# Combine stage between the first MoE and the attention projections: pair sum moved into an accumulating DMA, gate rows kept resident, prologue and steady loop rescheduled

A Trainium2 kernel in Tile, reviewed for correctness before it was run.

## The reference

~~~python
import math
import jax, jax.numpy as jnp
from jax import lax
import numpy as np
D_MODEL = 1024
BATCH = 1
SEQ = 1024
DEPTH = 2
GRID_W = 64
CTX_LEN = 256
N_MIXERS = 2
EPS = 1e-6
D_RNN = 1024
RG_BLOCKS = 8
RG_BLOCK = D_RNN // RG_BLOCKS
CONV_W = 4
CONV_LEFT = 2
RG_C = 8.0
DA_HEADS = 8
DA_HEAD_DIM = D_MODEL // DA_HEADS // 2
ROPE_THETA = 10000.0
Q_BLOCK = 128
N_EXPERTS = 32
N_GROUPS = 4
EXPERTS_PER_GROUP = N_EXPERTS // N_GROUPS
TOP_K = 2
D_EXPERT = 512
MOE_BLOCK = 128
kernel_name = 'hybrid_rglru_diffattn_groupmoe_block'
def rms_norm(x, g):
    xf = x.astype(jnp.float32)
    y = xf * lax.rsqrt(jnp.mean(xf * xf, axis=-1, keepdims=True) + EPS)
    return y.astype(x.dtype) * g
def modulate(h, shift, scale):
    return h * (1.0 + scale) + shift
def adaln_chunks(cond, w_mod, b_mod):
    return jnp.split(jax.nn.silu(cond) @ w_mod + b_mod, 6, axis=-1)
def centred_dwconv(x, w, b):
    T = x.shape[1]
    xp = jnp.pad(x, ((0, 0), (CONV_LEFT, CONV_W - 1 - CONV_LEFT), (0, 0)))
    y = xp[:, 0:T] * w[0]
    for k in range(1, CONV_W):
        y = y + xp[:, k:k + T] * w[k]
    return y + b
def rglru_coeffs(u, wa, ba, wi, bi, lam):
    B_, T, _ = u.shape
    ur = u.reshape(B_, T, RG_BLOCKS, RG_BLOCK)
    r = jax.nn.sigmoid(jnp.einsum('btnk,nkj->btnj', ur, wa).reshape(B_, T, D_RNN) + ba)
    i = jax.nn.sigmoid(jnp.einsum('btnk,nkj->btnj', ur, wi).reshape(B_, T, D_RNN) + bi)
    log_a = -RG_C * r.astype(jnp.float32) * jax.nn.softplus(-lam.astype(jnp.float32))
    a = jnp.exp(log_a)
    b = jnp.sqrt(-jnp.expm1(2.0 * log_a)) * (i * u).astype(jnp.float32)
    return a, b
def _combine(left, right):
    a1, b1 = left
    a2, b2 = right
    return a1 * a2, a2 * b1 + b2
def linear_scan(a, b, h0, reverse):
    A, H = lax.associative_scan(_combine, (a, b), axis=1, reverse=reverse)
    if h0 is None:
        return H
    return H + A * h0[:, None, :]
def rglru_mixer(hx, hc, w_in, conv_w, conv_b, ga_w, ga_b, gx_w, gx_b, lam, w_out, need_ctx):
    def branches(h):
        y, u = jnp.split(h @ w_in, 2, axis=-1)
        return jax.nn.gelu(y), centred_dwconv(u, conv_w, conv_b)
    yx, ux = branches(hx)
    yc, uc = branches(hc)
    hs_x = None
    hs_c = None
    for d in range(2):
        rev = d == 1
        a_c, b_c = rglru_coeffs(uc, ga_w[d], ga_b[d], gx_w[d], gx_b[d], lam[d])
        h_c = linear_scan(a_c, b_c, None, rev)
        h0 = h_c[:, 0] if rev else h_c[:, -1]
        a_x, b_x = rglru_coeffs(ux, ga_w[d], ga_b[d], gx_w[d], gx_b[d], lam[d])
        h_x = linear_scan(a_x, b_x, h0, rev)
        hs_x = h_x if hs_x is None else hs_x + h_x
        hs_c = h_c if hs_c is None else hs_c + h_c
    out_x = (hs_x.astype(hx.dtype) * yx) @ w_out
    out_c = (hs_c.astype(hc.dtype) * yc) @ w_out if need_ctx else None
    return out_x, out_c
def rope_tables(n_tokens):
    n_rows = n_tokens // GRID_W
    row = jnp.repeat(jnp.arange(n_rows), GRID_W).astype(jnp.float32)
    col = jnp.tile(jnp.arange(GRID_W), n_rows).astype(jnp.float32)
    n_freq = DA_HEAD_DIM // 4
    inv = 1.0 / (ROPE_THETA ** (jnp.arange(n_freq, dtype=jnp.float32) / n_freq))
    ang = jnp.stack([row, col], axis=-1)[:, :, None] * inv
    ang = jnp.broadcast_to(ang[:, :, None, :], (n_tokens, 2, 2, n_freq)).reshape(n_tokens, DA_HEAD_DIM)
    return jnp.cos(ang), jnp.sin(ang)
def apply_rope(x, cos, sin):
    xr = x.reshape(x.shape[:-1] + (2, 2, DA_HEAD_DIM // 4))
    rot = jnp.concatenate([-xr[..., 1:2, :], xr[..., 0:1, :]], axis=-2).reshape(x.shape)
    c = cos[:, None, None, :].astype(x.dtype)
    s = sin[:, None, None, :].astype(x.dtype)
    return x * c + rot * s
def diff_softmax_attend(q, k, v, lam, subln_g, lambda_init):
    s = jnp.einsum('bhiqd,bhikd->bhiqk', q, k).astype(jnp.float32)
    p = jax.nn.softmax(s, axis=-1)
    w = p[:, :, 0] - lam * p[:, :, 1]
    o = jnp.einsum('bhqk,bhkv->bhqv', w.astype(v.dtype), v)
    return rms_norm(o, subln_g) * (1.0 - lambda_init)
def diff_attn_mixer(hx, hc, w_qkv, lam_vecs, subln_g, w_o, lambda_init, need_ctx):
    B_, S, _ = hx.shape
    C = hc.shape[1]
    def project(h):
        T = h.shape[1]
        q, k, v = jnp.split(h @ w_qkv, 3, axis=-1)
        return (q.reshape(B_, T, DA_HEADS, 2, DA_HEAD_DIM),
                k.reshape(B_, T, DA_HEADS, 2, DA_HEAD_DIM),
                v.reshape(B_, T, DA_HEADS, 2 * DA_HEAD_DIM))
    qx, kx, vx = project(hx)
    qc, kc, vc = project(hc)
    cos, sin = rope_tables(S)
    qx = apply_rope(qx, cos, sin)
    kx = apply_rope(kx, cos, sin)
    scale = DA_HEAD_DIM ** -0.5
    qk_heads = lambda t: jnp.transpose(t, (0, 2, 3, 1, 4))
    v_heads = lambda t: jnp.transpose(t, (0, 2, 1, 3))
    lf = lam_vecs.astype(jnp.float32)
    lam = jnp.exp(jnp.sum(lf[0] * lf[1])) - jnp.exp(jnp.sum(lf[2] * lf[3])) + lambda_init
    kc_h = qk_heads(kc)
    vc_h = v_heads(vc)
    k_all = jnp.concatenate([qk_heads(kx), kc_h], axis=3)
    v_all = jnp.concatenate([v_heads(vx), vc_h], axis=2)
    qx_h = qk_heads(qx) * scale
    nb = S // Q_BLOCK
    q_blocks = jnp.moveaxis(qx_h.reshape(B_, DA_HEADS, 2, nb, Q_BLOCK, DA_HEAD_DIM), 3, 0)
    o = lax.map(lambda qb: diff_softmax_attend(qb, k_all, v_all, lam, subln_g, lambda_init), q_blocks)
    o = jnp.transpose(o, (1, 0, 3, 2, 4)).reshape(B_, S, D_MODEL)
    out_x = o @ w_o
    out_c = None
    if need_ctx:
        oc = diff_softmax_attend(qk_heads(qc) * scale, kc_h, vc_h, lam, subln_g, lambda_init)
        out_c = jnp.transpose(oc, (0, 2, 1, 3)).reshape(B_, C, D_MODEL) @ w_o
    return out_x, out_c
def moe_ffn(h, router_w, router_bias, w_gate, w_up, w_down):
    N, D = h.shape
    s = jax.nn.sigmoid((h @ router_w).astype(jnp.float32))
    s_sel = s + router_bias.astype(jnp.float32)
    grp_score = lax.top_k(s_sel.reshape(N, N_GROUPS, EXPERTS_PER_GROUP), 2)[0].sum(-1)
    grp = jnp.argmax(grp_score, axis=-1)
    in_grp = (jnp.arange(N_EXPERTS) // EXPERTS_PER_GROUP)[None, :] == grp[:, None]
    _, idx = lax.top_k(jnp.where(in_grp, s_sel, -jnp.inf), TOP_K)
    wts = jnp.take_along_axis(s, idx, axis=-1)
    wts = wts / jnp.sum(wts, axis=-1, keepdims=True)
    e_flat = idx.reshape(-1)
    t_flat = jnp.repeat(jnp.arange(N), TOP_K)
    w_flat = wts.reshape(-1)
    order = jnp.argsort(e_flat)
    e_s, t_s, w_s = e_flat[order], t_flat[order], w_flat[order]
    counts = jnp.bincount(e_flat, length=N_EXPERTS)
    starts = jnp.cumsum(counts) - counts
    padded = ((counts + MOE_BLOCK - 1) // MOE_BLOCK) * MOE_BLOCK
    p_ends = jnp.cumsum(padded)
    p_starts = p_ends - padded
    dest = p_starts[e_s] + jnp.arange(N * TOP_K) - starts[e_s]
    n_blocks = -(-(N * TOP_K) // MOE_BLOCK) + N_EXPERTS
    P = n_blocks * MOE_BLOCK
    buf_tok = jnp.zeros((P,), jnp.int32).at[dest].set(t_s.astype(jnp.int32))
    buf_w = jnp.zeros((P,), jnp.float32).at[dest].set(w_s)
    blk_exp = jnp.minimum(jnp.searchsorted(p_ends, jnp.arange(n_blocks) * MOE_BLOCK, side='right'), N_EXPERTS - 1)
    xb = h[buf_tok].reshape(n_blocks, MOE_BLOCK, D)
    def expert_block(args):
        xblk, e = args
        return (jax.nn.silu(xblk @ w_gate[e]) * (xblk @ w_up[e])) @ w_down[e]
    yb = lax.map(expert_block, (xb, blk_exp)).reshape(P, D)
    return jnp.zeros_like(h).at[buf_tok].add(yb * buf_w[:, None].astype(yb.dtype))
def setup_inputs(seed: int = 0) -> dict:
    key = jax.random.key(seed)
    ks = iter(jax.random.split(key, 40))
    f32 = jnp.float32
    nrm = lambda shape, sc: jax.random.normal(next(ks), shape, f32) * sc
    n_rg = (DEPTH + N_MIXERS - 1) // N_MIXERS
    n_da = DEPTH // N_MIXERS
    D = D_MODEL
    a8 = jax.random.uniform(next(ks), (n_rg, 2, D_RNN), f32, 0.9, 0.999)
    p = a8 ** (1.0 / RG_C)
    rg_lambda = jnp.log(p) - jnp.log1p(-p)
    return {
        'x': nrm((BATCH, SEQ, D), 1.0),
        'c': nrm((BATCH, D), 1.0),
        'ctx': nrm((BATCH, CTX_LEN, D), 1.0),
        'c_ctx': nrm((D,), 1.0),
        'w_mod': nrm((DEPTH, D, 6 * D), 0.5 * D ** -0.5),
        'b_mod': nrm((DEPTH, 6 * D), 0.02),
        'norm1_g': 1.0 + nrm((DEPTH, D), 0.05),
        'norm2_g': 1.0 + nrm((DEPTH, D), 0.05),
        'rg_w_in': nrm((n_rg, D, 2 * D_RNN), D ** -0.5),
        'rg_conv_w': nrm((n_rg, CONV_W, D_RNN), CONV_W ** -0.5),
        'rg_conv_b': nrm((n_rg, D_RNN), 0.02),
        'rg_gate_a_w': nrm((n_rg, 2, RG_BLOCKS, RG_BLOCK, RG_BLOCK), RG_BLOCK ** -0.5),
        'rg_gate_a_b': nrm((n_rg, 2, D_RNN), 0.02),
        'rg_gate_x_w': nrm((n_rg, 2, RG_BLOCKS, RG_BLOCK, RG_BLOCK), RG_BLOCK ** -0.5),
        'rg_gate_x_b': nrm((n_rg, 2, D_RNN), 0.02),
        'rg_lambda': rg_lambda,
        'rg_w_out': nrm((n_rg, D_RNN, D), D_RNN ** -0.5),
        'da_w_qkv': nrm((n_da, D, 3 * D), D ** -0.5),
        'da_lambda': nrm((n_da, 4, DA_HEAD_DIM), 0.1),
        'da_subln_g': 1.0 + nrm((n_da, 2 * DA_HEAD_DIM), 0.05),
        'da_w_o': nrm((n_da, D, D), D ** -0.5),
        'router_w': nrm((D, N_EXPERTS), D ** -0.5),
        'router_bias': nrm((N_EXPERTS,), 0.01),
        'moe_w_gate': nrm((DEPTH, N_EXPERTS, D, D_EXPERT), D ** -0.5),
        'moe_w_up': nrm((DEPTH, N_EXPERTS, D, D_EXPERT), D ** -0.5),
        'moe_w_down': nrm((DEPTH, N_EXPERTS, D_EXPERT, D), D_EXPERT ** -0.5),
        'final_g': 1.0 + nrm((D,), 0.05),
    }
def reference(x, c, ctx, c_ctx, w_mod, b_mod, norm1_g, norm2_g, rg_w_in, rg_conv_w, rg_conv_b,
              rg_gate_a_w, rg_gate_a_b, rg_gate_x_w, rg_gate_x_b, rg_lambda, rg_w_out,
              da_w_qkv, da_lambda, da_subln_g, da_w_o, router_w, router_bias,
              moe_w_gate, moe_w_up, moe_w_down, final_g):
    B_, S, D = x.shape
    C = ctx.shape[1]
    cond_x = c[:, None, :]
    cond_c = c_ctx[None, None, :]
    i_rg = 0
    i_da = 0
    for layer in range(DEPTH):
        need_ctx = layer < DEPTH - 1
        shx1, scx1, gx1, shx2, scx2, gx2 = adaln_chunks(cond_x, w_mod[layer], b_mod[layer])
        shc1, scc1, gc1, shc2, scc2, gc2 = adaln_chunks(cond_c, w_mod[layer], b_mod[layer])
        hx = modulate(rms_norm(x, norm1_g[layer]), shx1, scx1)
        hc = modulate(rms_norm(ctx, norm1_g[layer]), shc1, scc1)
        if layer % N_MIXERS == 0:
            ox, oc = rglru_mixer(hx, hc, rg_w_in[i_rg], rg_conv_w[i_rg], rg_conv_b[i_rg],
                                 rg_gate_a_w[i_rg], rg_gate_a_b[i_rg], rg_gate_x_w[i_rg],
                                 rg_gate_x_b[i_rg], rg_lambda[i_rg], rg_w_out[i_rg], need_ctx)
            i_rg += 1
        else:
            lambda_init = 0.8 - 0.6 * math.exp(-0.3 * layer)
            ox, oc = diff_attn_mixer(hx, hc, da_w_qkv[i_da], da_lambda[i_da], da_subln_g[i_da],
                                     da_w_o[i_da], lambda_init, need_ctx)
            i_da += 1
        x = x + gx1 * ox
        hx2 = modulate(rms_norm(x, norm2_g[layer]), shx2, scx2)
        if need_ctx:
            ctx = ctx + gc1 * oc
            hc2 = modulate(rms_norm(ctx, norm2_g[layer]), shc2, scc2)
            tokens = jnp.concatenate([hx2.reshape(-1, D), hc2.reshape(-1, D)], axis=0)
            y = moe_ffn(tokens, router_w, router_bias, moe_w_gate[layer], moe_w_up[layer], moe_w_down[layer])
            x = x + gx2 * y[:B_ * S].reshape(B_, S, D)
            ctx = ctx + gc2 * y[B_ * S:].reshape(B_, C, D)
        else:
            y = moe_ffn(hx2.reshape(-1, D), router_w, router_bias, moe_w_gate[layer], moe_w_up[layer], moe_w_down[layer])
            x = x + gx2 * y.reshape(B_, S, D)
    return rms_norm(x, final_g)
_drawn_inputs = setup_inputs
def setup_inputs(seed=0):
    import zlib
    import numpy as np
    out = dict(_drawn_inputs(seed))
    spreads = {}
    factors = {'rg_gate_a_b': 6.961, 'rg_gate_x_b': 4.724, 'da_subln_g': 4.146}
    for name, (base, spread) in spreads.items():
        noise = np.random.default_rng([zlib.crc32(name.encode()), seed]).standard_normal(out[name].shape)
        drawn = base * np.exp(spread * noise) if base else spread * noise
        out[name] = __import__('jax').numpy.asarray(drawn.astype(out[name].dtype))
    for name, factor in factors.items():
        out[name] = (out[name] * factor).astype(out[name].dtype)
    return out
~~~

## The kernel before

This version passed the check below.

Parts that the change does not touch are left out, as marked.

~~~python
import math
from contextlib import ExitStack
import numpy as np
import concourse.bass as bass
import concourse.tile as tile
from concourse import mybir
from concourse._compat import with_exitstack
from concourse.masks import make_identity
F32 = mybir.dt.float32
F32R = mybir.dt.float32r
I32 = mybir.dt.int32
AF = mybir.ActivationFunctionType
OP = mybir.AluOpType
AX = mybir.AxisListType
PSUM = bass.MemoryType.PSUM
DRAM = bass.MemoryType.DRAM
P = 128
D = 1024
KD = D // P
S = 1024
C = 256
T = S + C
E = 32
F = 512
KF = F // P
NB = 8
UL = 2 + C + 2 + S + 1
UO = UL - 3
XO = C + 2
EPS = 1e-6
BIG = 1.0e30
HEADS = 8
HD = 64
LAMBDA_INIT = 0.8 - 0.6 * math.exp(-0.3)
XT = S // P
TT = T // P
OOB = 1 << 20
FIRST = [0, 2, 1, 3, 4, 5]
ORDER = [g * 8 + i for i in range(8) for g in range(4)]
NR = 6
NM = 20
B = P // 2
# ... lines 43 to 51 left out
def model(ctx, tc, A, out):
    nc = tc.nc
    ctx.enter_context(tc.manual_schedule())
    def pool(name, bufs=1, side=None, space=None):
# ... lines 56 to 60 left out
        return tc.alloc_tile_pool(name=name, bufs=bufs, reuse_waits="tile" if space is not DRAM else "pool", **kw)
    dram = pool("dram", space=DRAM)
    modd = [dram.tile([2, 6 * D], F32, name=f"modd{l}") for l in range(2)]
    hsyd = dram.tile([D - 2 * P, T], F32, name="hsyd")
    xd = dram.tile([T, D], F32, name="xd")
    xe = dram.tile([S, D], F32, name="xe")
    od = dram.tile([S, D], F32, name="od")
    h2d = [dram.tile([T, D], F32, name="h2d0"), dram.tile([S, D], F32, name="h2d1")]
    yd = [dram.tile([2 * T, D], F32, name="yd0"), dram.tile([2 * S, D], F32, name="yd1")]
    slotd = [dram.tile([E * T, 3], I32, name="slotd0"), dram.tile([E * S, 3], I32, name="slotd1")]
    const = pool("const")
    ident = const.tile([P, P], F32, name="ident")
    make_identity(nc, ident)
    side = const.tile([P, 1], F32, name="side")
    nc.vector.memset(side[:B], 0.0)
    nc.vector.memset(side[B:], 1.0)
    ones = const.tile([P, P], F32, name="ones")
    nc.gpsimd.memset(ones, 1.0)
    spacer = const.tile([1, 1], F32, name="spacer")
    ie = const.tile([P, E], F32, name="ie")
    nc.gpsimd.iota(ie.bitcast(I32), pattern=[[1, E]], base=0, channel_multiplier=0)
    nc.vector.tensor_scalar(ie, ie.bitcast(I32), 1.0 / 64.0, None, op0=OP.mult)
    nblk = const.tile([P, E], I32, name="nblk")
    wide = [const.tile([P, UO], F32, name=f"wide{i}") for i in range(3)]
    htp = pool("ht", side="right")
    hth = htp.tile([P, KD, T], F32R, name="hth")
    htl = htp.tile([P, KD, T], F32R, name="htl")
    modp = pool("modp")
    vec = modp.tile([P, 104], F32, name="vec")
    crg = modp.tile([P, 16], F32, name="crg")
    crn = modp.tile([P, 16], F32, name="crn")
    cs = modp.tile([P, KD, 32], F32, name="cs")
# ... lines 93 to 97 left out
    crow = pb.tile([16, P], F32, name="crow")
    nc.sync.dma_start(crow[0:8, :], A["c"].rearrange("o (j p) -> (o j) p", p=P))
    nc.sync.dma_start(crow[8:16, :], A["c_ctx"].rearrange("(j p) -> j p", p=P))
    vrow = pb.tile([104, P], F32, name="vrow")
# ... lines 102 to 108 left out
    def mod_load(l, r, j, eng):
        res = []
        for h in range(2):
            wm = modp.tile([P, 1024], F32, name="wm", bufs=5)
            c0 = r * 2048 + h * 1024
            eng.dma_start(wm, A["w_mod"][l].rearrange("(j p) n -> p j n", p=P)[:, j, c0:c0 + 1024])
            res.append(wm)
        return res
    bmod = modp.tile([P, 512], F32, name="bmod")
    nc.vector.memset(bmod, 0.0)
    def mod_bias(l, r, eng):
        for v in range(2):
            eng.dma_start(bmod[v:P:32, :], A["b_mod"][l, r * 2048:(r + 1) * 2048].rearrange("(g n) -> g n", g=4))
    def mod_mm(ps, wm, j):
        for g in range(4):
            nc.tensor.matmul(ps[32 * g:32 * g + 32, :], cs[:, j, :], wm[g // 2][:, (g % 2) * 512:(g % 2 + 1) * 512],
                             start=(j == 0), stop=(j == KD - 1), tile_position=(0, 32 * g))
    def mod_out(l, r, ps):
        mt = modp.tile([P, 512], F32, name="mt", tag="wm", bufs=5)
# ... lines 128 to 131 left out
    mcol = [pl.tile([P, 2, 16], F32, name=f"mcol{l}") for l, pl in enumerate((modp, const))]
# ... lines 133 to 140 left out
    def mod_steps(rounds, pspool, tag, eng, beng, rest, ctag):
        todo = []
        for l, r in rounds:
            nxt = mod_load(l, r, 0, eng)
            for step in todo:
                step()
# ... lines 147 to 150 left out
            ps = pspool.tile([P, 512], F32, name="mps", tag=tag, bufs=1)
            for j in range(KD):
                cur = nxt
                if j + 1 < KD:
                    nxt = mod_load(l, r, j + 1, eng)
                mod_mm(ps, cur, j)
                if j + 1 < KD:
                    yield
            todo = [lambda l=l, r=r, ps=ps: mod_out(l, r, ps)]
            if r == 0:
                mt = mod_out(l, r, ps)
                def cols(l=l, mt=mt):
                    ps = pspool.tile([P, 512], F32, name="cps", tag=ctag[0], bufs=ctag[1])
# ... lines 164 to 168 left out
    def rsqrt_start(pl, sums, n, tag="rs", width=D):
        v = pl.tile([P, n], F32, name=tag + "v", bufs=2)
        w = pl.tile([P, n], F32, name=tag + "w", bufs=2)
# ... lines 172 to 181 left out
    def rsqrt_alu(pl, dst, sums, n, tag="rs", width=D):
        v = [pl.tile([P, n], F32, name=f"{tag}v{k}", bufs=1) for k in range(3)]
        w = pl.tile([P, n], F32, name=tag + "w", bufs=1)
        g = pl.tile([P, n], I32, name=tag + "g", bufs=1)
# ... lines 186 to 201 left out
    vps = psA.tile([P, 512], F32, name="vps", tag="mod", bufs=1)
    nc.tensor.transpose(vps[:, :16], crow, ident[:16, :16])
    nc.scalar.activation(cs[:, :, 0:2].rearrange("p j v -> p v j"), vps[:, :16].rearrange("p (v j) -> p v j", v=2), AF.Silu)
    def src_tok(k):
        rows = A["ctx"][0] if k == 0 else A["x"][0, (k - 1) * 2 * P:k * 2 * P, :]
        return rows.rearrange("(a p) d -> p a d", p=P)
    def bcast_mod(dst, l, v, ch, n=D):
        nc.sync.dma_start(dst, modd[l][v, ch * D:ch * D + n].partition_broadcast(P))
    def mod_rows(pl, l, v, ch_shift, ch_scale, gname, tag, gt=None):
        g = pl.tile([P, D], F32, name=f"g{tag}", bufs=1)
        s = pl.tile([P, D], F32, name=f"s{tag}", bufs=1)
        if gt is None:
            gt = pl.tile([P, D], F32, name=f"n{gname}")
            nc.sync.dma_start(gt, A[gname][l].partition_broadcast(P))
        bcast_mod(s, l, v, ch_shift)
        bcast_mod(g, l, v, ch_scale)
        nc.vector.scalar_tensor_tensor(g, g, 1.0, gt, op0=OP.add, op1=OP.mult)
        return g, s, gt
    raws = {}
    def w_raw(key, src):
        raw = rawp.tile([P, KD, P], F32, name="raw", bufs=2)
# ... lines 223 to 225 left out
    def w_split(key):
        raw = raws.pop(key)
        wh = wsp.tile([P, KD, P], F32R, name="wh", bufs=2)
        wl = wsp.tile([P, KD, P], F32R, name="wl", bufs=2)
# ... lines 230 to 236 left out
    def load_g(b):
        gr = pcp.tile([P, 4, P], F32, name="gr", bufs=1)
# ... lines 239 to 241 left out
    def split_g(b):
        gr = raws.pop(("g", b))
        gh = pcp.tile([P, 4, P], F32R, name="gh", bufs=1)
        gl = pcp.tile([P, 4, P], F32R, name="gl", bufs=1)
# ... lines 246 to 253 left out
    sums = pb.tile([P, TT], F32, name="sums")
    rstds = pb.tile([P, TT], F32, name="rstds")
    def b_load(k):
        xn[k] = pb.tile([P, 2, D], F32, name="xt", bufs=TT // 2)
        nc.sync.dma_start(xn[k], src_tok(k))
    def b_sq(k):
        for a in range(2):
            sq = pb.tile([P, D], F32, name="sq", bufs=1)
# ... lines 262 to 267 left out
    def b_trans(k):
        ht_ps[k] = [psA.tile([P, KD, P], F32, name="pt", tag="pt", bufs=2) for a in range(2)]
# ... lines 270 to 289 left out
    def b_low(k, engines):
        c = slice(2 * k * P, 2 * (k + 1) * P)
        hi, lo = (w[:, :, c].rearrange("p j (a t) -> p j a t", a=2) for w in (hth, htl))
        h = turned(k)
        for a, eng in enumerate(engines):
            eng.tensor_tensor(lo[:, :, a, :], h[:, :, a, :], hi[:, :, a, :].bitcast(F32), OP.subtract)
    PIECES = [(0, C), (C, 512), (C + 512, 512)]
    GP = [(0, 512), (512, 512), (1024, UO - 1024)]
# ... lines 298 to 303 left out
    def u_piece(i, w):
        pu = psA.tile([P, 512], F32, name="u0", tag="u0", bufs=2)
# ... lines 306 to 337 left out
    vps = psA.tile([P, 512], F32, name="vps", tag="u0", bufs=2)
# ... lines 339 to 341 left out
    t0 = pb.tile([P, 16], F32, name="t0")
    t1 = pb.tile([P, 16], F32, name="t1")
    t2 = pb.tile([P, 16], F32, name="t2")
# ... lines 345 to 385 left out
    empty = pb.tile([P, E * T // P, 3], I32, name="empty")
# ... lines 387 to 394 left out
    upad = pcp.tile([P, UL], F32, name="upad")
# ... lines 396 to 418 left out
    def proj(key, tag, evac):
        w = ws.pop(key)
        for i, pc in enumerate(PIECES):
            ps = psC.tile([P, 512], F32, name="ps_" + tag, tag="uy", bufs=4)
# ... lines 423 to 426 left out
    def u_conv(b):
        uc = wide[2] if b % 2 == 0 else pcp.tile([P, UO], F32, name="uc", bufs=1)
# ... lines 429 to 432 left out
        uh = pcp.tile([P, UO], F32R, name="uh")
        ul = pcp.tile([P, UO], F32R, name="ul")
        hi_lo(nc, uh, ul, uc)
        uts[b] = (uc, uh, ul)
    def gates(b):
# ... lines 438 to 440 left out
        for q in (2, 0, 1, 3):
            d = q % 2
            o = pcp.tile([P, UO], F32, name=f"gate{q}", bufs=2 if q == 2 else 1)
            bias = vec[:, (40 if q < 2 else 56) + d * 8 + b:(40 if q < 2 else 56) + d * 8 + b + 1]
            for (c0, n) in GP:
                ps = psC.tile([P, 512], F32, name="ps_g", tag="g", bufs=3)
# ... lines 447 to 450 left out
    def recur_a(b, gts):
        uc = uts.pop(b)[0]
        ts = []
        for d in range(2):
            r, i = gts[d], gts[2 + d]
            nc.vector.tensor_tensor(i, i, uc, OP.mult)
            tt_ = pcp.tile([P, UO], F32, name=f"tanh{d}")
            qq = wide[b % 2]
            col = slice(d * 8 + b, d * 8 + b + 1)
            nc.scalar.activation(tt_, r, AF.Tanh, scale=crn[:, col])
# ... lines 461 to 488 left out
    def y_evac(b):
        ys[b] = wide[b % 2][:, 0:T]
        def evac(i, ps):
            c0, n = PIECES[i]
# ... lines 493 to 504 left out
    pu = psC.tile([P, 512], F32, name="ps_u", tag="uy", bufs=4)
# ... lines 506 to 540 left out
    def y_piece(w, i, tag, bufs):
        ps = psC.tile([P, 512], F32, name="ps_y", tag=tag, bufs=bufs)
# ... lines 543 to 564 left out
    while fillers:
        fill()
    sty = wide[2][:, 0:D - 2 * P]
    nc.sync.dma_start(sty.rearrange("p (b t) -> p b t", t=P), hsyd.rearrange("(b p) t -> p b t", p=P)[:, :, C:C + P])
    early = {j: rawp.tile([P, KD, P], F32, name="raw", bufs=2).rearrange("p k t -> p (k t)") for j in range(2)}
    early.update({j: modp.tile([P, D], F32, name="wm", bufs=5) for j in range(2, 7)})
# ... lines 571 to 591 left out
    def post_mixer(l, N, variant, prep, w_src, x_src, x_dst, groups, w_col=None, head=None, early=None):
# ... lines 593 to 595 left out
        def weights_pool():
            st["mraw"] = pool("mraw")
            st["raws"] = [st["mraw"].tile([P, 2048], F32, name=f"wr{i}") for i in range(NR)]
# ... lines 599 to 601 left out
        parts = [(gup.tile([P, 2 * D], F32R, name=f"wh{i}"), gup.tile([P, 2 * D], F32R, name=f"wl{i}")) for i in range(4)]
        pst = pool("pst", side="right")
        sts = {}
        def bank(kind, bufs):
            if "ps" in st:
                return st["ps"].tile([P, 512], F32, name=kind, bufs=bufs)
            return head.ps.tile([P, 512], F32, name=kind, tag="m", bufs=3)
# ... lines 609 to 619 left out
        def split(i, between=None):
            if i < n:
                src = prep(3, sts[i], bank, i)
                sh = pst.tile([P, KD, P], F32R, name="sth", bufs=2)
                sl = pst.tile([P, KD, P], F32R, name="stl", bufs=2)
# ... lines 625 to 641 left out
        upper = pd.tile([P, P], F32, name="upper")
        nc.gpsimd.affine_select(upper, ones, pattern=[[1, P]], compare_op=OP.is_gt, fill=0.0, base=0,
                                channel_multiplier=-1)
        rwt = pd.tile([P, KD, E], F32, name="rwt")
        rbt = pd.tile([P, E], F32, name="rbt")
        def raw_tile():
            return pd.tile([P, D if head else D - 2 * P], F32, name="straw", bufs=3 if head else 2)
        xt, o, h2s, h2t, scat = {}, {}, {}, {}, []
        lgt = pd.tile([P, n, E], F32, name="lgt")
        def load(i):
            if i < n:
                if i not in sts:
                    sts[i] = prep(0, raw_tile(), bank, i)
                xt[i] = pd.tile([P, D], F32, name="xres", bufs=3)
# ... lines 656 to 665 left out
        def w_load(j):
            name, bufs = [("h2", 2), ("h2", 2), ("xres", 3), ("xres", 3), ("h2t", 1), ("gate0", 1), ("gm0", 1),
                          ("sm0", 1)][j]
            raw = pd.tile([P, D], F32, name=name, bufs=bufs)
# ... lines 670 to 672 left out
        macc = pd.tile([P, E], F32, name="macc")
        row = pd.tile([P, 2, n, 4], I32, name="row")
        def rows_load():
            nc.sync.dma_start(rbt, A["router_bias"].partition_broadcast(P))
            nc.sync.dma_start(rwt, A["router_w"].rearrange("(j p) e -> p j e", p=P))
            gt = raw_tile() if head else pd.tile([P, D], F32, name="h2", bufs=2)
            nc.sync.dma_start(gt, A["norm2_g"][l].partition_broadcast(P))
            for v in sorted({variant(t) for t in range(n)}):
                g1 = pd.tile([P, D], F32, name=f"gate{v}", bufs=1)
                bcast_mod(g1, l, v, 2)
                g2, s2, _ = mod_rows(pd, l, v, 3, 4, "norm2_g", f"m{v}", gt)
                rows[v] = (g1, g2, s2)
# ... lines 685 to 694 left out
        def norm(i):
            _, g2, s2 = rows[variant(i)]
            x1 = xt.pop(i)
            h2 = pd.tile([P, D], F32, name="h2", bufs=2)
            ss = pd.tile([P, 1], F32, name="ss2", bufs=2)
            nc.scalar.activation(h2, x1, AF.Square, accum_out=ss)
            nc.gpsimd.dma_start(x_dst(i), x1)
            rstd = pd.tile([P, 1], F32, name="rstd2", bufs=2)
# ... lines 703 to 707 left out
        def trans(i):
            h2 = h2s.pop(i)
            h2t[i] = pd.tile([P, D], F32, name="h2t", bufs=1).rearrange("p (j t) -> p j t", j=KD)
# ... lines 711 to 723 left out
        def router(a, m):
            mx = max(g[1] for g in groups)
            B3, B4 = [P, m, E], [P, 2, m, E]
            def tl(nm, shape, axis=1):
                full = pd.tile(list(shape[:axis]) + [mx] + list(shape[axis + 1:]), F32, name=nm, bufs=1)
# ... lines 729 to 776 left out
        def slots(a, m):
# ... lines 778 to 786 left out
            rank = pd.tile([P, 2, m], F32, name=f"rank{m}", bufs=1)
# ... lines 788 to 901 left out
    def st0(step, raw, ps, t):
# ... lines 903 to 907 left out
        c0 = t * P + C if t < XT else (t - XT) * P
        return [(0, v)] + [(KD - 2 + i, wide[i][:, c0:c0 + P].unsqueeze(1)) for i in range(2)]
    def x_in(t):
        return A["x"][0, t * P:(t + 1) * P, :] if t < XT else A["ctx"][0, (t - XT) * P:(t - XT + 1) * P, :]
# ... lines 912 to 914 left out
    def moe(l, N, mraw, raws, keep=False):
# ... lines 916 to 920 left out
        raws = raws + [(pm if i in ends else pr).tile([P, 2 * D], F32, name=f"wr{i}") for i in range(NR, NM)]
        tabs = pm.tile([P, NB64, E, 3], I32, name="tabs")
        flat = pm.tile([P, 1, 3], I32, name="tabj")
        halves = [w[:, i * 512:(i + 1) * 512] for w in wide for i in range(2)]
        xfs, x1s, xms = halves[0:2], halves[2:4], halves[4:6]
        xt = pm.tile([P, 4, P], F32, name="xt")
        act = pm.tile([P, F], F32, name="act")
        hm = pm.tile([P, F], F32, name="hm")
        ht = pm.tile([P, KF, B], F32, name="ht")
        yms = [pm.tile([P, F], F32, name=f"ym{i}") for i in range(2)]
        curs = [pm.tile([P, 3], I32, name=f"cur{i}") for i in range(3)]
        p_x = ps.tile([P, 4, P], F32, name="p_x")
        p_g = ps.tile([P, F], F32, name="p_g")
        p_h = ps.tile([P, KF, B], F32, name="p_h")
        p_y = ps.tile([P, F], F32, name="p_y")
# ... lines 936 to 938 left out
        h2v = h2d[l][0:N, :].rearrange("n (h d) -> (n h) d", h=2)
        ydv = yd[l][0:2 * N, :].rearrange("n (h d) -> (n h) d", h=2)
        def tab_load(j0, j1):
            for h in range(2):
# ... lines 943 to 1046 left out
                            nc.gpsimd.dma_start(flat[h * B:(h + 1) * B, 0, :], slotd[l][0:E * N, :].rearrange(
                                "(j p e) c -> j p e c", e=E, p=B)[bass.ds(j, 1), :, ORDER[e], :].rearrange(
                                    "o p c -> (o p) c"))
                        halve(flat)
                        gather(xms[0], flat[:, 0, 0:1])
                        x_t(xms[0])
                        gate_up(e)
                        turn(None, e, curs[2])
                        nc.gpsimd.tensor_copy(curs[2], flat[:, 0, :])
                    if nxt is not None:
                        x_t(nxt)
                    nc.gpsimd.tensor_copy(curs[e % 2], curs[2])
            with more.Else():
                turn(nxt, *prev)
                nc.gpsimd.tensor_copy(curs[e % 2], tab(e, b))
        for e in range(5):
            know(e)
        for xb in halves:
            nc.vector.memset(xb, 0.0)
        for k in range(NR, NM):
            load(k)
        tab_load(0, 1)
        halve(tabs[:, 0])
        fetch(0, 0)
        fetch(1, 0)
        tab_load(1, NB64)
        for j in range(1, NB64):
            halve(tabs[:, j])
        x_t(rows_of(0, 0))
        fetch(0, 1)
        for e in range(E):
            n = count(ORDER[e])
            know(e + 5)
            expect(e, 0)
            gate_up(e)
            fetch(e + 1, 1)
            fetch(e + 2, 0)
            finish(e, 0, (e - 1, curs[(e - 1) % 2]))
            for k in ([] if e == 0 else [6 * e - 2, 6 * e - 1]) + list(range(6 * e, 6 * e + 4)):
                load(k + NM)
        down(E - 1)
        y_out(curs[(E - 1) % 2])
        ps.release()
        pr.release()
        if keep:
            tail = [w[:, 0:D] for w in wide[:2]]
            bcast_mod(tail[0], l, 0, 5)
            nc.sync.dma_start(tail[1], A["final_g"].partition_broadcast(P))
            return pm, [last[t] for t in range(N // P)] + tail
        pm.release()
    moe(0, T, *mraw)
    mraw[0].release()
    pw = pool("pw", side="right")
    pa = pool("pa", side="right")
    htp = pool("ht1", side="right")
    hth = htp.tile([P, KD, T], F32R, name="hth")
    htl = htp.tile([P, KD, T], F32R, name="htl")
    con3 = pool("con3")
    pq = pool("pq")
    pe_ = pool("pe")
    psE = pool("psE", space=PSUM)
    wqkv = A["da_w_qkv"][0].rearrange("(j p) n -> p j n", p=P)
    qkvw = {}
    qraw = {}
    def qkv_load(h):
        for s_ in range(3):
            for k in range(2):
                raw = pw.tile([P, 4, P], F32, name="qraw", bufs=6)
                c0 = s_ * D + h * P
                nc.sync.dma_start(raw, wqkv[:, k * 4:(k + 1) * 4, c0:c0 + P])
                qraw[(h, s_, k)] = raw
    def qkv_split(h, eng):
        wh = pw.tile([P, KD, 384], F32R, name="qwh", bufs=1)
        wl = pw.tile([P, KD, 384], F32R, name="qwl", bufs=1)
        for s_ in range(3):
            for k in range(2):
                sl = (slice(None), slice(k * 4, k * 4 + 4), slice(s_ * P, s_ * P + P))
                raw = qraw.pop((h, s_, k))
                nc.scalar.copy(wh[sl], raw)
                eng.tensor_tensor(wl[sl], raw, wh[sl].bitcast(F32), OP.subtract)
        qkvw[h] = (wh, wl)
    cost = pa.tile([P, XT, HD], F32, name="cost")
    sint = pa.tile([P, XT, HD], F32, name="sint")
    nc.sync.dma_start(cost, A["rope_cos"].rearrange("(t p) d -> p t d", p=P))
    nc.sync.dma_start(sint, A["rope_sin"].rearrange("(t p) d -> p t d", p=P))
    nlam = pq.tile([P, 1], F32, name="nlam")
    ssq = con3.tile([P, XT, HEADS], F32, name="ssq")
    sub = con3.tile([P, 1], F32, name="sub")
    nc.sync.dma_start(sub, A["da_subln_g"].rearrange("o p -> p o"))
    nc.vector.tensor_scalar(sub, sub, 1.0 - LAMBDA_INIT, None, op0=OP.mult)
    lvp = pw.tile([P, 4, P], F32, name="qraw", bufs=6).rearrange("p a b -> p (a b)")
    lv = lvp[:, 0:4 * HD].rearrange("p (a d) -> p a d", a=4)
    nc.sync.dma_start(lvp[:, 0:4 * HD], A["da_lambda"][0].rearrange("a d -> (a d)").partition_broadcast(P))
    lp = lvp[:, 4 * HD:6 * HD].rearrange("p (a d) -> p a d", a=2)
    ls = pe_.tile([P, 2], F32, name="ls")
    nc.vector.tensor_tensor(lp, lv[:, 0::2, :], lv[:, 1::2, :], OP.mult)
    nc.vector.tensor_reduce(ls, lp, AX.X, OP.add)
    nc.scalar.activation(ls, ls, AF.Exp)
    nc.vector.tensor_tensor(nlam, ls[:, 1:2], ls[:, 0:1], OP.subtract)
    nc.scalar.activation(ls, ls, AF.Sqrt)
    nc.vector.tensor_scalar(nlam, nlam, -LAMBDA_INIT, None, op0=OP.add)
    KT, KL, KC, V = [], [], [], []
    def kv_tiles(pl, i):
        KT.append(pl.tile([P, 2, T], F32R, name=f"KT{i}"))
        KL.append(pl.tile([P, T], F32R, name=f"KL{i}"))
        KC.append(pl.tile([P, C], F32R, name=f"KC{i}"))
        V.append((pq if i == 0 else pl).tile([P, TT, P], F32, name=f"V{i}"))
    kv_tiles(pa, 0)
    QS = {}
    QK = {}
    def qkv(h, t, pp, tag, nb):
        wh, wl = qkvw[h]
        c0, n = (0, 384) if t < XT else (P, 256)
        acc = pp.tile([P, 512], F32, name="qkv", tag=tag, bufs=nb)
        tc_ = slice(t * P, (t + 1) * P)
        for j in range(KD):
            mm3(nc, acc[:, :n], hth[:, j, tc_], htl[:, j, tc_], wh[:, j, c0:c0 + n], wl[:, j, c0:c0 + n],
                j == 0, j == KD - 1)
        nc.scalar.copy(V[h % 2][:, t, :], acc[:, n - P:n])
        qk = pa.tile([P, 4, 2, HD], F32, name="qk", bufs=3)
        if t < XT:
            t1 = pa.tile([P, 256], F32, name="rt1")
            t2 = pa.tile([P, 256], F32, name="rt2")
            nc.vector.tensor_tensor(t1.rearrange("p (r d) -> p r d", d=HD), acc[:, 0:256].rearrange("p (r d) -> p r d", d=HD),
                                    cost[:, t:t + 1, :].to_broadcast([P, 4, HD]), OP.mult)
            v5 = lambda ap: ap.rearrange("p (r a s f) -> p r a s f", r=4, a=2, s=2)
            sv = sint[:, t, :].rearrange("p (a s f) -> p a s f", a=2, s=2)
            for s_ in range(2):
                nc.vector.tensor_tensor(v5(t2)[:, :, :, s_, :], v5(acc[:, 0:256])[:, :, :, 1 - s_, :],
                                        sv[:, :, s_, :].unsqueeze(1).to_broadcast([P, 4, 2, 16]), OP.mult)
            dup = lambda ap: ap.rearrange("p (r d) -> p r d", d=HD).unsqueeze(2).to_broadcast([P, 4, 2, HD])
            nc.vector.tensor_tensor(qk, dup(t1), dup(t2), OP.add)
        else:
            nc.vector.tensor_copy(qk[:, 2:4, :, :],
                                  acc[:, 0:P].rearrange("p (r d) -> p r d", d=HD).unsqueeze(2).to_broadcast([P, 2, 2, HD]))
        QK[(h, t)] = qk
    def qk_t(h, t, pp, tag, nb):
        qk = QK.pop((h, t))
        b = h % 2
        pt = pp.tile([P, 4, P], F32, name="qkt", tag=tag, bufs=nb)
        tc_ = slice(t * P, (t + 1) * P)
        for i in range(0 if t < XT else 2, 4):
            nc.tensor.transpose(pt[:, i, :], qk[:, i, :, :].rearrange("p a d -> p (a d)"), ident)
        if t < XT:
            qs = pq.tile([P, 2, P], F32R, name="QS", bufs=9)
            QS[(h, t)] = qs
            nc.scalar.copy(qs, pt[:, 0:2, :])
        nc.scalar.copy(KT[b][:, :, tc_], pt[:, 2:4, :])
        def low():
            if t < XT:
                nc.vector.tensor_tensor(qs[HD:P, 0, :], pt[HD:P, 0, :], qs[HD:P, 0, :].bitcast(F32), OP.subtract)
                nc.vector.tensor_tensor(qs[0:HD, 1, :], pt[0:HD, 1, :], qs[0:HD, 1, :].bitcast(F32), OP.subtract)
                nc.vector.tensor_tensor(KL[b][0:HD, tc_], pt[0:HD, 2, :], KT[b][0:HD, 0, tc_].bitcast(F32), OP.subtract)
            else:
                nc.vector.tensor_tensor(KC[b][:, (t - XT) * P:(t - XT + 1) * P], pt[:, 2, :],
                                        KT[b][:, 0, tc_].bitcast(F32), OP.subtract)
            nc.vector.tensor_tensor(KL[b][HD:P, tc_], pt[HD:P, 3, :], KT[b][HD:P, 1, tc_].bitcast(F32), OP.subtract)
        return low
    grow = {}
    def e_gate(v):
        grow[v] = wide[0][:, 0:D]
        bcast_mod(grow[v], 0, v, 5)
    e_gate(0)
    qkv_load(0)
    qkv_split(0, nc.vector)
    ex, ey, ez, er, hps, eh = {}, {}, {}, {}, {}, {}
    def e_load_y(t):
        ey[t] = pe_.tile([P, D], F32, name="cy0", bufs=5)
        ez[t] = wide[1 + t % 2][:, 0:D]
        nc.sync.dma_start(ey[t], yd[0][t * P:(t + 1) * P, :])
        nc.sync.dma_start(ez[t], yd[0][T + t * P:T + (t + 1) * P, :])
    def e_load_x(t):
        ex[t] = pe_.tile([P, D], F32, name="cx", bufs=3)
        nc.sync.dma_start(ex[t], xd[t * P:(t + 1) * P, :])
    def e_sum(t, eng):
        eng.tensor_tensor(ey[t], ey[t], ez.pop(t), OP.add)
    def e_scale(t):
        nc.vector.tensor_tensor(ey[t], ey[t], grow[0 if t < XT else 1], OP.mult)
        if t == XT - 1:
            e_gate(1)
    def e_add(t, eng):
        eng.tensor_tensor(ex[t], ex[t], ey[t], OP.add)
        if t < XT:
            nc.gpsimd.dma_start(xe[t * P:(t + 1) * P, :], ex[t])
    def e_root(t):
        ss = pe_.tile([P, 1], F32, name="ess", bufs=2)
        nc.scalar.activation(ey[t], ex[t], AF.Square, accum_out=ss)
        er[t] = rsqrt_start(pe_, ss, 1, "er")
    def e_norm(t):
        rstd = pe_.tile([P, 1], F32, name="erstd", bufs=2)
        rsqrt_end(rstd, er.pop(t))
        nc.vector.tensor_scalar(ey[t], ex.pop(t), rstd, None, op0=OP.mult)
    def e_trans(t):
        hps[t] = psE.tile([P, KD, P], F32, name="ept", bufs=2)
        eh[t] = ey.pop(t)
        transpose_tile(hps[t], eh[t])
    def e_evac(t):
        pt = hps.pop(t)
        v = 0 if t < XT else 1
        h = eh[t].rearrange("p (j t) -> p j t", j=KD)
        for j in range(KD):
            nc.scalar.activation(h[:, j, :], pt[:, j, :], AF.Identity, bias=mcol[1][:, v, j:j + 1],
                                 scale=mcol[1][:, v, 8 + j:9 + j])
        nc.scalar.copy(hth[:, :, t * P:(t + 1) * P], h)
    def e_low(t):
        h = eh.pop(t).rearrange("p (j t) -> p j t", j=KD)
        c = slice(t * P, (t + 1) * P)
        nc.vector.tensor_tensor(htl[:, :, c], h, hth[:, :, c].bitcast(F32), OP.subtract)
    def on(t, f, *args):
        if 0 <= t < TT:
            return f(t, *args)
    e_load_x(0)
    e_load_y(0)
    e_load_y(1)
    e_load_x(1)
    e_sum(0, nc.vector)
    e_scale(0)
    e_add(0, nc.vector)
    e_root(0)
    e_load_y(2)
    e_load_x(2)
    e_sum(1, nc.gpsimd)
    e_norm(0)
    e_scale(1)
    e_add(1, nc.vector)
    e_trans(0)
    e_root(1)
    e_sum(2, nc.gpsimd)
    e_scale(2)
    e_evac(0)
    e_norm(1)
    e_load_y(3)
    e_add(2, nc.gpsimd)
    e_low(0)
    e_trans(1)
    e_root(2)
    e_load_y(4)
    e_load_x(3)
    e_sum(3, nc.gpsimd)
    for t in range(TT):
        on(t + 5, e_load_y)
        on(t + 4, e_load_x)
        on(t + 3, e_scale)
        on(t + 2, e_norm)
        on(t + 1, e_evac)
        on(t + 3, e_add, nc.gpsimd)
        on(t + 4, e_sum, nc.gpsimd)
        on(t + 1, e_low)
        qkv(0, t, psE, "qkv", 2)
        on(t + 3, e_root)
        on(t + 2, e_trans)
        if t > 0:
            qk_t(0, t - 1, psE, "qkt", 2)()
    qk_t(0, TT - 1, psE, "qkt", 2)()
    psE.release()
    pe_.release()
    pf = pool("pf")
    kv_tiles(pf, 1)
    qkv_load(1)
    qkv_split(1, nc.vector)
    psF = pool("psF", space=PSUM)
    p1, p2, wT = (w[:, 0:T] for w in wide)
    wT = wT.rearrange("p (k t) -> p k t", t=P)
    sc_ = psF.tile([P, 2, T], F32, name="sc")
    flat = sc_.rearrange("p h t -> p (h t)")
    SP = [[(0, 512), (512, 512), (1024, 256)], [(0, 256), (256, 512), (768, 512)]]
    stat = {}
    ots = {}
    def scores(h, i, late=None):
        b = h % 2
        qs = QS.pop((h, i))
        def piece(half, k, first):
            c0, n = SP[half][k]
            o = flat[:, half * T + c0:half * T + c0 + n]
            if not first and (half, k) == (0, 2):
                nc.tensor.matmul(o, qs[:, 0, :], KC[b], start=False, stop=True)
            elif first:
                nc.tensor.matmul(o, qs[:, half, :], KT[b][:, half, c0:c0 + n], start=True, stop=False)
            else:
                r = slice(half * HD, (half + 1) * HD)
                nc.tensor.matmul(o, qs[r, half, :], KL[b][r, c0:c0 + n], start=False, stop=True,
                                 tile_position=(half * HD, 0))
        for (half, k, first) in ((0, 0, 1), (0, 1, 1), (1, 0, 1), (1, 1, 1), (0, 0, 0), (1, 0, 0), (0, 1, 0), (1, 1, 0)):
            piece(half, k, first)
        if late is not None:
            late()
        for (half, k, first) in ((0, 2, 1), (0, 2, 0), (1, 2, 1), (1, 2, 0)):
            piece(half, k, first)
    def softmax(h, i):
        st = pf.tile([P, 8], F32, name="st", bufs=3)
        for half in range(2):
            nc.vector.tensor_reduce(st[:, half:half + 1], sc_[:, half, :], AX.X, OP.max)
            nc.vector.tensor_scalar(st[:, 2 + half:3 + half], st[:, half:half + 1], -0.125, None, op0=OP.mult)
        for half, p in ((0, p1), (1, p2)):
            nc.scalar.activation(p, sc_[:, half, :], AF.Exp, bias=st[:, 2 + half:3 + half], scale=0.125,
                                 accum_out=st[:, 4 + half:5 + half])
        stat[(h, i)] = st
    def weigh(h, i):
        st = stat[(h, i)]
        nc.vector.reciprocal(st[:, 6:8], st[:, 4:6])
        nc.vector.scalar_tensor_tensor(st[:, 0:1], st[:, 4:5], st[:, 7:8], nlam, op0=OP.mult, op1=OP.mult)
        nc.vector.scalar_tensor_tensor(p1, p2, st[:, 0:1], p1, op0=OP.mult, op1=OP.add)
    def w_t():
        for g in range(3):
            n = 4 if g < 2 else 2
            pt = psF.tile([P, 4, P], F32, name="wtp", tag="m", bufs=3)
            for j in range(n):
                k = g * 4 + j
                nc.tensor.transpose(pt[:, j, :], p1[:, k * P:(k + 1) * P], ident)
            nc.scalar.copy(wT[:, g * 4:g * 4 + n, :], pt[:, 0:n, :])
    def p_v(h, i):
        st = stat.pop((h, i))
        po = psF.tile([P, 512], F32, name="po", tag="m", bufs=3)
        for k in range(TT):
            nc.tensor.matmul(po[:, 0:P], wT[:, k, :], V[h % 2][:, k, :], start=(k == 0), stop=(k == TT - 1))
        ot = pf.tile([P, P], F32, name="ot", bufs=3)
        sq = pf.tile([P, P], F32, name="osq", bufs=1)
        nc.scalar.activation(ot, po[:, 0:P], AF.Copy, scale=st[:, 6:7])
        nc.scalar.activation(sq, ot, AF.Square, accum_out=ssq[:, i, h:h + 1])
        if h + 1 < HEADS:
            nc.gpsimd.dma_start(od[i * P:(i + 1) * P, h * P:(h + 1) * P], ot)
        else:
            ots[i] = ot
    steps = [(h, i) for h in range(HEADS) for i in range(XT)]
    todo = {0: [0, 1], 1: [2], 2: [3], 3: [4], 4: [5], 5: [6], 6: [7, 8], 7: [9]}
    pend = []
    prev = []
    def flush():
        while pend:
            qk_t(*pend.pop(0), psF, "m", 3)()
    def step(h, i, more=None):
        scores(h, i, flush if i == 0 else None)
        if prev:
            w_t()
        low = [qk_t(*a, psF, "m", 3) for a in pend] if i == XT - 1 else []
        if low:
            pend.clear()
        if more is not None:
            more()
        if h == HEADS - 1:
            p_v(*prev.pop())
        softmax(h, i)
        for f in low:
            f()
        if prev:
            p_v(*prev.pop())
        prev.append((h, i))
    for h in range(HEADS - 1):
        for i in range(XT):
            if i == 0 and h + 2 < HEADS:
                qkv_load(h + 2)
            step(h, i)
            new = todo[i]
            if i == XT - 1:
                for t in new:
                    qkv(h + 1, t, psF, "m", 3)
            weigh(h, i)
            if i < XT - 1:
                for t in new:
                    qkv(h + 1, t, psF, "m", 3)
            flush()
            pend += [(h + 1, t) for t in new]
            if i == XT - 1 and h + 2 < HEADS:
                qkv_split(h + 2, nc.gpsimd)
    class last_head:
        ps = psF
        @staticmethod
        def first(i, more=None):
            if i < XT:
                step(HEADS - 1, i, more)
            else:
                w_t()
                more()
                p_v(*prev.pop())
            if i == 0:
                htp.release()
                pa.release()
                pw.release()
        @staticmethod
        def second(i):
            if i < XT:
                weigh(HEADS - 1, i)
            if i == 0:
                rsqrt_alu(pf, ssq[:, :, 0:HEADS - 1], ssq[:, :, 0:HEADS - 1], XT * (HEADS - 1), "ors", P)
        @staticmethod
        def close():
            psF.release()
            pf.release()
            pq.release()
    def st1(step, raw, bank, t):
        h = HEADS - 1
        c = h * P
        if step == 0:
            nc.sync.dma_start(raw[:, 0:c], od[t * P:(t + 1) * P, 0:c])
            return raw
        if step == 1:
            for k in range(h):
                d = slice(k * P, (k + 1) * P)
                nc.scalar.activation(raw[:, d], raw[:, d], AF.Copy, scale=ssq[:, t, k:k + 1])
            return
        if step == 2:
            rsqrt_alu(con3, ssq[:, t, h:], ssq[:, t, h:], 1, "orl", P)
            nc.vector.tensor_scalar(raw[:, c:], ots.pop(t), ssq[:, t, h:], None, op0=OP.mult)
            return
        res = []
        for g in range(2):
            pt = bank("pt2", 2).rearrange("p (a b) -> p a b", a=4)
            for j in range(4):
# ... lines 1455 to 1463 left out
    for t in range(XT):
        y0 = pz.tile([P, D], F32, name="cy0", bufs=XT)
        y1 = pz.tile([P, D], F32, name="cy1", bufs=XT)
        nc.sync.dma_start(y0, yd[1][t * P:(t + 1) * P, :])
        nc.sync.dma_start(y1, yd[1][S + t * P:S + (t + 1) * P, :])
        zy.append((y0, y1))
    zs = pz.tile([P, XT], F32, name="zs")
    rz = pz.tile([P, XT], F32, name="rz")
# ... lines 1472 to 1505 left out
_INS = ["x", "c", "ctx", "c_ctx", "w_mod", "b_mod", "norm1_g", "norm2_g", "rg_w_in", "rg_conv_w", "rg_conv_b",
        "rg_gate_a_w", "rg_gate_a_b", "rg_gate_x_w", "rg_gate_x_b", "rg_lambda", "rg_w_out", "da_w_qkv", "da_lambda",
        "da_subln_g", "da_w_o", "router_w", "router_bias", "moe_w_gate", "moe_w_up", "moe_w_down", "final_g"]
def kernel(**inputs):
# ... lines 1510 to 1515 left out
    for n, a in data.items():
        arrays[f"in_{n}_dram"] = a
        aps[n] = nc.dram_tensor(f"in_{n}_dram", a.shape, mybir.dt.from_np(a.dtype), kind="ExternalInput").ap()
    out = nc.dram_tensor("out_0_dram", (1, S, D), F32, kind="ExternalOutput").ap()
# ... lines 1520 to 1524 left out
~~~

## The change

The stage that adds the two expert outputs to the residual after layer 0 is simplified. The second expert row is added to the first by an accumulating DMA issued from GpSimd, so the `ez` buffers and the GpSimd and Vector additions go away. That frees `wide[1]`, so that `wide[0]` and `wide[1]` can hold both gate rows for the whole stage. Loading, adding and storing become `e_load`, `e_add` and `e_store`, with the QKV weight load and split placed among the first tiles, so that loads run ahead.

~~~diff
--- before.py
+++ after.py
@@ -1201,32 +1201,20 @@
                 nc.vector.tensor_tensor(KC[b][:, (t - XT) * P:(t - XT + 1) * P], pt[:, 2, :],
                                         KT[b][:, 0, tc_].bitcast(F32), OP.subtract)
             nc.vector.tensor_tensor(KL[b][HD:P, tc_], pt[HD:P, 3, :], KT[b][HD:P, 1, tc_].bitcast(F32), OP.subtract)
         return low
-    grow = {}
-    def e_gate(v):
-        grow[v] = wide[0][:, 0:D]
-        bcast_mod(grow[v], 0, v, 5)
-    e_gate(0)
-    qkv_load(0)
-    qkv_split(0, nc.vector)
-    ex, ey, ez, er, hps, eh = {}, {}, {}, {}, {}, {}
-    def e_load_y(t):
+    grow = {v: wide[v][:, 0:D] for v in range(2)}
+    ex, ey, er, hps, eh = {}, {}, {}, {}, {}
+    def e_load(t):
         ey[t] = pe_.tile([P, D], F32, name="cy0", bufs=5)
-        ez[t] = wide[1 + t % 2][:, 0:D]
+        ex[t] = pe_.tile([P, D], F32, name="cx", bufs=3)
         nc.sync.dma_start(ey[t], yd[0][t * P:(t + 1) * P, :])
-        nc.sync.dma_start(ez[t], yd[0][T + t * P:T + (t + 1) * P, :])
-    def e_load_x(t):
-        ex[t] = pe_.tile([P, D], F32, name="cx", bufs=3)
+        nc.gpsimd.dma_start(ey[t], yd[0][T + t * P:T + (t + 1) * P, :], accum_op=OP.add)
         nc.sync.dma_start(ex[t], xd[t * P:(t + 1) * P, :])
-    def e_sum(t, eng):
-        eng.tensor_tensor(ey[t], ey[t], ez.pop(t), OP.add)
-    def e_scale(t):
+    def e_add(t):
         nc.vector.tensor_tensor(ey[t], ey[t], grow[0 if t < XT else 1], OP.mult)
-        if t == XT - 1:
-            e_gate(1)
-    def e_add(t, eng):
-        eng.tensor_tensor(ex[t], ex[t], ey[t], OP.add)
+        nc.vector.tensor_tensor(ex[t], ex[t], ey[t], OP.add)
+    def e_store(t):
         if t < XT:
             nc.gpsimd.dma_start(xe[t * P:(t + 1) * P, :], ex[t])
     def e_root(t):
         ss = pe_.tile([P, 1], F32, name="ess", bufs=2)
@@ -1254,47 +1242,36 @@
         nc.vector.tensor_tensor(htl[:, :, c], h, hth[:, :, c].bitcast(F32), OP.subtract)
     def on(t, f, *args):
         if 0 <= t < TT:
             return f(t, *args)
-    e_load_x(0)
-    e_load_y(0)
-    e_load_y(1)
-    e_load_x(1)
-    e_sum(0, nc.vector)
-    e_scale(0)
-    e_add(0, nc.vector)
+    for v in range(2):
+        bcast_mod(grow[v], 0, v, 5)
+    for t in range(3):
+        e_load(t)
+    qkv_load(0)
+    e_load(3)
+    e_add(0)
     e_root(0)
-    e_load_y(2)
-    e_load_x(2)
-    e_sum(1, nc.gpsimd)
+    qkv_split(0, nc.vector)
     e_norm(0)
-    e_scale(1)
-    e_add(1, nc.vector)
     e_trans(0)
+    e_add(1)
     e_root(1)
-    e_sum(2, nc.gpsimd)
-    e_scale(2)
     e_evac(0)
+    e_add(2)
+    e_root(2)
     e_norm(1)
-    e_load_y(3)
-    e_add(2, nc.gpsimd)
     e_low(0)
     e_trans(1)
-    e_root(2)
-    e_load_y(4)
-    e_load_x(3)
-    e_sum(3, nc.gpsimd)
     for t in range(TT):
-        on(t + 5, e_load_y)
-        on(t + 4, e_load_x)
-        on(t + 3, e_scale)
+        on(t + 4, e_load)
+        on(t + 3, e_add)
+        on(t + 3, e_root)
+        on(t + 3, e_store)
+        on(t + 1, e_evac)
         on(t + 2, e_norm)
-        on(t + 1, e_evac)
-        on(t + 3, e_add, nc.gpsimd)
-        on(t + 4, e_sum, nc.gpsimd)
         on(t + 1, e_low)
         qkv(0, t, psE, "qkv", 2)
-        on(t + 3, e_root)
         on(t + 2, e_trans)
         if t > 0:
             qk_t(0, t - 1, psE, "qkt", 2)()
     qk_t(0, TT - 1, psE, "qkt", 2)()
~~~

## The check

The check is the build for the chip, then a run in the instruction-level simulator with its race detector on. The run must end, and the outputs must be finite and agree with the reference within bounds. The ways it can end:

A. it passes
B. a data race: two accesses to the same memory (SBUF, PSUM or DRAM) that nothing orders, a PSUM bank conflict among them
C. a semaphore race: a wait that different increments can meet, or an increment or clear that is not ordered with a wait and can change what the wait sees
D. deadlock or hang: instructions wait on each other for ever, whether the build finds the cycle, the simulator stops, or the run times out
E. NaN or inf turns up in an output or on the way
F. wrong values: finite, but they differ from the reference by more than the check allows
G. a read of memory that was never written or still holds another tile's data, or an access out of bounds
H. the build refuses the kernel: no space, an operand or instruction that the hardware rules do not allow, or a check of the builder such as low-precision accumulation
I. the chip stops the program with an error

## The review, before the run

**Accumulating load.** `ey[t]` is written by `nc.sync.dma_start(ey[t], yd[0][...])`. It is then written again by `nc.gpsimd.dma_start(..., accum_op=OP.add)`. Both name the same tile, so Tile orders the second after the first and the Vector multiply after both. The Trainium skill's DMA page allows accumulation only from GpSimd, which is where it is issued. The dtype is F32 on both sides and no destination element repeats. Safe.

**Gate rows.** `grow[0]` and `grow[1]` sit in `wide[0]` and `wide[1]`. `ez` is gone, so nothing else writes them before `p1, p2, wT`. The last reader is `e_add(9)` in trip 6. Indexing by `t < XT` is right. Safe.

**`cy0`, 5 slots.** `e_load(t + 4)` in trip t needs the slot of tile t-1. Its last reader, `e_low(t-1)`, ran in trip t-2 or in the prologue. Safe.

**`cx`, 3 slots.** In the loop, `e_load(t + 4)` needs `ex[t+1]`, which `e_norm(t+1)` released one trip earlier. In the prologue, `e_load(3)` is the fourth `cx` tile and stands before `e_norm(0)`, which frees the first. Only the sync queue waits there. `e_add(0)`, `e_root(0)`, `qkv_split(0)` and `e_norm(0)` need only DMAs issued earlier, so with per-engine order there is no cycle. A builder that demanded releases in global code order would refuse it, so some risk remains.

**Root and norm.** The `er` tiles have two slots. `e_root(3)` follows `e_norm(1)`, and in the loop only t+2 and t+3 are open together. Safe.

**PSUM.** `ept` takes two banks times two, `qkv` two and `qkt` two: eight in all. `e_trans(t+2)` follows `e_evac(t)`. Safe.

**QKV.** `hth` and `htl` for tile t are finished in trip t-1, before `qkv(0, t)`. `qkv_load(0)` precedes `qkv_split(0, nc.vector)`. Safe.

**GpSimd queue.** Its order is accumulations 0 to 3, then accumulation 4, store 3, and so on. No accumulation depends on a later store. Safe.

**Stores to `xe`: the place that deserves the least trust.** The old `e_add` ended with the DMA to `xe`, so each call for a tile below `XT` stored its rows, including the prologue's tiles 0, 1 and 2. The new `e_add` only multiplies and adds; the DMA is now in `e_store`.

The only call is `on(t + 3, e_store)` inside `for t in range(TT)`. Its arguments run 3, 4, …, 12. `on` drops 10 and above, and `t < XT` drops 8 and 9. So `e_store` writes tiles 3 to 7, that is rows 384 to 1023 of `xe`. The prologue calls `e_add(0)`, `e_add(1)` and `e_add(2)` with no `e_store`. `e_norm` then does `ex.pop(t)`, so those tiles cannot be stored later.

Rows 0 to 383 of `xe`, declared `[S, D]`, therefore have no writer. The attention input is unaffected, because it comes from `ex` on chip. The residual is affected: `xe` is the only place this stage saves the new x, and layer 1's post-mixer must load it into `xres` through `x_src`. That call is in the omitted lines, but the buffer has no other purpose.

Three of the eight residual tiles are thus read from DRAM that was never written, and the simulator fills such memory with NaN. No race arises, because no write exists to race with. The symptom is either the uninitialised read itself or NaN in `x1`, its sum of squares, the router and the output. Finite wrong values would need DRAM that held finite values, zero-filled for example.

**Numerics.** The order of additions is unchanged: y0 + y1, scale, then x. Safe.

Chances: A 4%, B 3%, C 1%, D 10%, E 32%, F 4%, G 43%, H 2%, I 1%.

Forecast: G.

## The result

The version produced NaN or inf.

~~~text
NonfiniteError: xe_63 has 131072 nan elements, 100%
~~~

## The repair

A later version passed the same check. Against the failing version:

~~~diff
--- before.py
+++ after.py
@@ -1245,26 +1245,29 @@
             return f(t, *args)
     for v in range(2):
         bcast_mod(grow[v], 0, v, 5)
     for t in range(3):
         e_load(t)
     qkv_load(0)
     e_load(3)
     e_add(0)
     e_root(0)
+    e_store(0)
     qkv_split(0, nc.vector)
     e_norm(0)
     e_trans(0)
     e_add(1)
     e_root(1)
+    e_store(1)
     e_evac(0)
     e_add(2)
     e_root(2)
+    e_store(2)
     e_norm(1)
     e_low(0)
     e_trans(1)
     for t in range(TT):
         on(t + 4, e_load)
         on(t + 3, e_add)
         on(t + 3, e_root)
         on(t + 3, e_store)
         on(t + 1, e_evac)
~~~

## Which parts matter

Each of these was run through the same check:

- only the part of the repair at lines 1254 to 1254 (from `qkv_split(0, nc.vector)`) of the failing version: produced NaN or inf, as before
- only the part of the repair at lines 1259 to 1259 (from `e_evac(0)`) of the failing version: produced NaN or inf, as before
- only the part of the repair at lines 1262 to 1262 (from `e_norm(1)`) of the failing version: produced NaN or inf, as before
- the repair without its part at lines 1254 to 1254 (from `qkv_split(0, nc.vector)`) of the failing version: produced NaN or inf, as before
- the repair without its part at lines 1259 to 1259 (from `e_evac(0)`) of the failing version: produced NaN or inf, as before
- the repair without its part at lines 1262 to 1262 (from `e_norm(1)`) of the failing version: produced NaN or inf, as before

## Why

The fault is three missing calls. Before the change, `e_add` ended with the DMA `nc.gpsimd.dma_start(xe[t * P:(t + 1) * P, :], ex[t])`, so every tile below `XT` that was added was also stored, the prologue's `e_add(0)`, `e_add(1)` and `e_add(2)` included.

The change moved that DMA into a new function, `e_store`. Its only call is `on(t + 3, e_store)` inside `for t in range(TT)`, with `TT` equal to 10. The arguments run from 3 to 12. `on` drops 10 and above, and `if t < XT` with `XT` equal to 8 drops 8 and 9. Stores therefore happen for tiles 3 to 7, which are rows 384 to 1023 of `xe`.

The prologue still calls `e_add(0)`, `e_add(1)` and `e_add(2)`, which now compute `ex[t]` and store nothing. `e_norm(t)` then does `ex.pop(t)`, so no later call could save those tiles. Rows 0 to 383 of `xe`, which is declared `[S, D]` in DRAM, have no writer in this stage.

The attention projections are not touched by this, because they are fed from `ex` on chip through `ey`, `hth` and `htl`.

The tool's count fits. A full `xe` holds 1024 × 1024 = 1048576 elements. The message reports 131072, which is 128 × 1024, exactly one tile of rows, and says that 100% of them are NaN. The simulator fills memory that was never written with NaN, so an access to one unstored tile finds nothing else. The reading code is in the lines left out. The message does not say which of the three tiles was met first.

The repair adds `e_store(0)` after `e_root(0)`, `e_store(1)` after `e_root(1)`, and `e_store(2)` after `e_root(2)`. Each call stands after the `e_add` that completes the tile and before the `e_norm` that pops it; `e_norm(2)` comes in the first trip of the loop. With the loop's calls, tiles 0 to 7 are all written.

The partial runs show that all three calls are needed. Any one alone still gave NaN, and so did the repair without any one of them. The three holes are independent, and one unwritten tile is enough to stop the run.

This is a cure: the missing data is written, and nothing in the check is bypassed. The repair leaves the rest of the change as it was, and that version passed. The accumulating DMA, the resident `grow` rows, the early `e_load(3)` and the new order of the loop therefore have nothing to do with the fault.

The evidence does not show how far the NaN would have spread, since the run was stopped at `xe`.

## On a chip

The fault would do harm on a chip too: rows 0 to 383 of `xe` would keep whatever that DRAM held before, and whatever reads them back would take stale data in place of the saved x, perhaps with no error. This rests on the code, where this stage does not write those rows; nothing shown says what such DRAM holds on a chip.

## The review in hindsight

The review found the cause exactly. The deciding step was counting the arguments of `on(t + 3, e_store)`, "3, 4, …, 12", applying both bounds, and setting the result against the prologue's `e_add` calls, which used to store.

It then chose G at 43% over E at 32%. The sentence that left the letter open is "The symptom is either the uninitialised read itself or NaN in `x1`". The review had itself stated that the simulator fills never-written memory with NaN. `xe` is an F32 DRAM tile of its own in the `dram` pool, and nothing printed puts an earlier tile in its place, so fresh NaN was the more likely report. The message did in fact name NaN, and in `xe` itself, before `x1` or the router came into it.

The 10% kept for a deadlock over the early `e_load(3)` proved unneeded: the repaired version keeps that line in the same place and passed.

## What to carry to other kernels

When a function that computes and stores is split in two, list every call of the old function, prologue calls included, and check that each has its matching store. For a software-pipelined loop, write out the range of arguments that each stage receives after its bounds tests, add the prologue's calls, and compare the union with the rows that the buffer declares. When a hole is found in F32 DRAM that no earlier tile held, expect the simulator to report NaN. Each missing store is a fault of its own: here any one of the three was enough to keep the failure.
